# A change to a kernel

A Trainium2 kernel in Tile. Each change is traced through the code before it is run; then its result is given, and at the end why.

## The inputs

From the reference program:

~~~python
D_MODEL = 2048
BATCH = 1
SEQ = 256
DEPTH = 1
CTX_LEN = 256
GRID_W = 64
HEAD_DIM = 64
N_Q_HEADS = D_MODEL // (2 * HEAD_DIM)
N_KV_HEADS = N_Q_HEADS // 4
ATTN_WIDTH = N_Q_HEADS * HEAD_DIM
KV_WIDTH = N_KV_HEADS * HEAD_DIM
POOL_WINDOWS = (2, 4, 8, 16)
POOL_GROUPS = len(POOL_WINDOWS)
POOL_WIDTH = D_MODEL - ATTN_WIDTH
POOL_GROUP_DIM = POOL_WIDTH // POOL_GROUPS
MIX_WIDTH = ATTN_WIDTH + POOL_WIDTH
IN_WIDTH = ATTN_WIDTH + 2 * KV_WIDTH + POOL_WIDTH
D_FF = 4 * D_MODEL
WINDOW = 128
BLOCK = 128
ROPE_BASE = 10000.0
N_MOD = 6
EPS = 1e-6
NEG_INF = -1e30
HEAD_DIM_2 = 128
N_HEADS = 4
BRANCH_WIDTH = N_HEADS * HEAD_DIM_2
N_BRANCHES = 4
DIFF_DIM = HEAD_DIM_2 // 2
IDX_HEADS = 16
IDX_DIM = 64
TOPK_MAX = 256
DILATED_CONFIGS = ((128, 1), (512, 4), (2048, 16))
N_BUCKETS = 32
MAX_DISTANCE = 2048
BLOCK_Q = 128
RMS_EPS = 1e-6
N_BIAS_HEADS = 3 * N_HEADS
QKV_COLS = 3 * BRANCH_WIDTH
IN_OFFSETS = tuple(int(o) for o in np.cumsum(IN_SIZES)[:-1])
def setup_inputs(seed=0):
    out = dict(first_inputs(seed))
    for name, value in second_inputs(seed + 1).items():
        if name != "x":
            out[name + "_2"] = value
    return out
def setup_inputs(seed=0):
    import zlib
    import numpy as np
    out = dict(_drawn_inputs(seed))
    spreads = {}
    factors = {'ctx': 2.785,
     'norm_attn_w': 8.0,
     'norm_mlp_w': 4.705,
     'attn_sink': 8.0,
     'diff_lq1_2': 200.0,
     'diff_lk1_2': 6.645,
     'diff_lq2_2': 45.368,
     'diff_lk2_2': 14.811,
     'diff_subln_w_2': 4.587}
    for name, (base, spread) in spreads.items():
        noise = np.random.default_rng([zlib.crc32(name.encode()), seed]).standard_normal(out[name].shape)
        drawn = base * np.exp(spread * noise) if base else spread * noise
        out[name] = jnp.asarray(drawn.astype(out[name].dtype))
    for name, factor in factors.items():
        out[name] = (out[name] * factor).astype(out[name].dtype)
    return out
~~~

## The kernel

This version passes the check below. Parts that the changes do not touch are left out, as marked.

~~~python
from collections import deque
from contextlib import ExitStack
import concourse.bass as bass
import concourse.tile as tile
from concourse import mybir
from concourse._compat import with_exitstack
FP32 = mybir.dt.float32
F32R = mybir.dt.float32r
AF = mybir.ActivationFunctionType
OP = mybir.AluOpType
AX = mybir.AxisListType
PSUM = bass.MemoryType.PSUM
DRAM = bass.MemoryType.DRAM
D = 2048
T = 256
EPS = 1e-6
NEG = -1e30
# ... lines 18 to 25 stand in the diff
C2_TRI, C2_CNT, C2_CAUSAL, C2_SCORE, C2_N = 0, 256, 512, 768, 1024
Z0, GATE0, DSA0, IDXQ0, IDXK0, FOX0, FOXF0, DIFF0, DIL0 = 0, 2048, 10240, 11776, 12800, 12880, 14416, 14420, 15956
@with_exitstack
def two_blocks_kernel(ctx: ExitStack, tc: tile.TileContext, I, out: bass.AP):
    nc = tc.nc
    ctx.enter_context(tc.manual_schedule())
    V, S, G, PE = nc.vector, nc.scalar, nc.gpsimd, nc.tensor
    const = ctx.enter_context(tc.tile_pool(name="const", bufs=1))
    raw_p = ctx.enter_context(tc.tile_pool(name="raw", bufs=RAW))
    w_p = ctx.enter_context(tc.tile_pool(name="w", bufs=5))
    xr = ctx.enter_context(tc.tile_pool(name="xr", bufs=8))
    nat = ctx.enter_context(tc.tile_pool(name="nat", bufs=1))
    dram = ctx.enter_context(tc.tile_pool(name="scratch", bufs=1, space=DRAM))
    ps_p = ctx.enter_context(tc.tile_pool(name="ps", bufs=1, space=PSUM))
    banks = {"acc": 4, "ada": 1, "b": 3}
    def bank(shape, name="bk", tag="b"):
        return ps_p.tile(shape, FP32, tag=tag, name=name, bufs=banks[tag])
    def xtile(tag, dt=F32R, shape=(128, 4, 256)):
        return xr.tile(list(shape), dt, tag=tag, name="x" + tag)
    def act(out_, in_, func=AF.Copy, **kw):
        S.activation(out=out_, in_=in_, func=func, **kw)
    def sub_lo(lo, full, hi):
        V.tensor_tensor(out=lo, in0=full, in1=hi.bitcast(FP32), op=OP.subtract)
    def bc(ap, shape):
        return ap.to_broadcast(shape)
    hp, lp, cq = deque(), deque(), deque()
    ctx_on = [False]
    def step(q):
        while q:
            try:
                next(q[0])
                return True
            except StopIteration:
                q.popleft()
        return False
    lp_rate, due = [1.0], [0.0]
    def beside(w):
        due[0] += w
        while due[0] >= 1:
            due[0] -= 1
            step(lp)
    def tick():
        if not step(hp) and ctx_on[0]:
            step(cq)
        beside(lp_rate[0])
    def drain(q):
        while step(q):
# ... lines 73 to 75 left out
    AHEAD = 3
    extra = dict(pool=None, until=0, live=0, main=0)
    from_extra, with_issue = set(), {}
    w_units, wtiles = [], {}
    accs = {}
    after_item, g_part = {}, []
# ... lines 82 to 93 left out
    def issue():
# ... lines 95 to 97 left out
        if items[i][1] is None:
# ... lines 99 to 112 left out
        if i in with_issue:
            with_issue.pop(i)()
        if it[0] == "w":
            _, parts, kt, n = it
            v = r[:, 0:kt * n].rearrange("p (k n) -> p k n", k=kt)
            for src, c0, c1 in parts:
                nc.sync.dma_start(v[:, :, c0:c1], src.rearrange("(k p) n -> p k n", p=128))
# ... lines 120 to 126 left out
    def prep():
# ... lines 128 to 132 left out
        while i not in raws:
            issue()
        r = raws[i]
        if it[0] == "w":
            _, parts, kt, n = it
            kh = kt // 2
            wh = w_p.tile([128, kh, n], F32R, tag="wh", name="wh")
            wl = w_p.tile([128, kh, n], F32R, tag="wl", name="wl")
            src = r[h] if parts is None else r[:, h * kh:(h + 1) * kh, :]
            act(wh, src)
            sub_lo(wl, src, wh)
            wtiles[i, h] = (wh, wl)
            state["uw"] += 1
            done = h == 1
        elif it[0] == "av":
            _, key, k, _ = it
            rf = r.rearrange("p k n -> p (k n)")
            c = cst[:, k, 0:1]
            if not g_part:
                g_part.append(extra["pool"].tile([128, 2048], FP32, tag="raw", name="g_part", bufs=RAW_EXTRA))
                V.tensor_scalar(g_part[0], rf, c, None, op0=OP.mult)
            else:
                for h_ in range(2):
                    s_ = slice(1024 * h_, 1024 * h_ + 1024)
                    V.scalar_tensor_tensor(out=g_part[0][:, s_], in0=rf[:, s_], scalar=c, in1=g_part[0][:, s_],
                                           op0=OP.mult, op1=OP.add)
            done = True
        else:
            kind, key, k, _ = it
            n_k = 4 if kind == "ak" else FILL if key == ("g", 5) else 16
            n = r.shape[2]
            if k == 0:
                accs[key] = bank([128, n], "adab", "ada")
            for j in range(4):
# ... lines 167 to 173 stand in the diff
        if done:
            raws.pop(i)
            if it[1] is None:
                return
            extra["live" if i in from_extra else "main"] -= 1
            issue()
# ... lines 180 to 182 left out
    def ahead(n=AHEAD):
        while n and state["uw"] < min(w_used[0] + AHEAD, len(w_units)) and not (
                state["hold"] is not None and state["up"] >= state["hold"] and next_kind() != "w"):
            prep()
            n -= 1
    def take(i, h, n=AHEAD):
        w_used[0] += 1
        while (i, h) not in wtiles:
            prep()
        ahead(n)
        return wtiles.pop((i, h))
    def mm3(acc, xs, wh, wl, first, last):
        hi, lo = xs
        PE.matmul(out=acc, lhsT=hi, rhs=wh, start=first, stop=False)
        PE.matmul(out=acc, lhsT=hi, rhs=wl, start=False, stop=False)
        PE.matmul(out=acc, lhsT=lo, rhs=wh, start=False, stop=last)
    def use_item(i, k0, klast, pairs, ticks=True):
        kt = items[i][2]
        kh = kt // 2
        for h in range(2):
            wh, wl = take(i, h)
            for j in range(kh):
                k = k0 + h * kh + j
                for acc, lhs in pairs:
                    mm3(acc, lhs(k), wh[:, j], wl[:, j], k == 0, k == klast)
            if ticks:
                tick()
    def new_acc(n=512):
        return bank([128, n], "acc", "acc")
    def block(idx, lhs, n=512):
        a = [new_acc(n) for _ in range(2)]
# ... lines 214 to 220 left out
    def pair(order, lhs, before=None):
        acc = [[new_acc() for _ in range(2)] for _ in range(2)]
        n = max(g for _, g, _ in order)
        for e, g, i in order:
            if before:
                before(g)
            use_item(i, 4 * g, 4 * n + 3, [(acc[e][t], (lambda k, t=t: lhs(k, t))) for t in range(2)])
        return acc
# ... lines 229 to 233 left out
    def w_block(w, r0, c0, kts=16, n=512):
        return [add_w("w", [(w[r0 + 512 * g:r0 + 512 * (g + 1), c0:c0 + n], 0, n)], 4, n) for g in range(kts // 4)]
    w_ada, w_in, w_out = I["w_ada"][0], I["w_in"][0], I["w_out"][0]
    w_up, w_down = I["w_mlp_up"][0], I["w_mlp_down"][0]
    w_in2, w_out2 = I["w_in_2"][0], I["w_out_2"][0]
    w_br = I["w_branch_2"][0]
    COLS = {"q0": 0, "q1": 512, "kv": 1024, "u0": 1536, "u1": 2048}
    win_blk = {}
    GROUPS = ((0, 2), (2, 2), (4, 4), (8, 4), (12, 4))
    LAST = len(GROUPS) - 1
    def ada_k(chunk, g, k):
        k0, n = GROUPS[g]
        c = chunk * D + k0 * 128
        add_direct("ak", ("col", chunk, g), k, w_ada[512 * k:512 * (k + 1), c:c + n * 128])
    ada_q, KINDS = deque(), []
    for key, chunk in (("g", 2), ("mod", 4), ("mod", 3)):
        for k in range(16):
            ada_q.append(((key, chunk), k, w_ada[128 * k:128 * (k + 1), chunk * D:(chunk + 1) * D]))
    def ada_n(n):
        for _ in range(n):
            if ada_q:
                add_direct(KINDS.pop(0) if KINDS else "an", *ada_q.popleft())
# ... lines 256 to 259 left out
    IN_ORDER = (("q0", "q1", "u0", "u1", "kv"),) * LAST + (("kv", "u0", "u1", "q0", "q1"),)
    for g, (k0, n) in enumerate(GROUPS):
        nxt = [(c, g + 1, k) for c in range(2) for k in range(4)] if g < LAST else []
        for nm in IN_ORDER[g]:
            win_blk[nm, g] = add_w("w", [(w_in[128 * k0:128 * (k0 + n), COLS[nm]:COLS[nm] + 512], 0, 512)], n, 512)
            for _ in range(2):
                if nxt:
                    ada_k(*nxt.pop(0))
                elif g == LAST and len(ada_q) > 48 - ADA_IN:
                    ada_n(1)
    wo_blk = {}
    def add_wo(n, g):
        wo_blk[n, g] = add_w("w", [(w_out[512 * g:512 * (g + 1), 512 * n:512 * n + 512], 0, 512)], 4, 512)
# ... lines 273 to 279 stand in the diff
                add_wo(n + e, g)
                ada_n(ADA_REST)
    assert not ada_q
    up_blk, down_blk, fill_unit = {}, {}, []
    for k in range(16):
        ada_q.append((("g", 5), k, w_ada[128 * k:128 * (k + 1), 5 * D:6 * D]))
    KINDS.extend(["an"] * FILL + ["av"] * (16 - FILL))
# ... lines 287 to 291 left out
    for c in range(4):
        for n in range(4):
            up_blk[c, n] = []
            for e, g in BOTH if c + n == 0 else [] if c == 0 and n == 1 else [(0, g) for g in range(4)]:
                up_blk[c, n].append((e, g, wtile(w_up, 512 * g, c * 2048 + (n + e) * 512)))
                if c:
                    count[0] += 1
                    ada_n(count[0] % 2)
                elif n + g + e == 0:
                    fill_unit.append(len(units))
                    ada_n(FILL)
        for n in range(4):
            down_blk[c, n] = [wtile(w_down, c * 2048 + 512 * g, n * 512) for g in range(4)]
    assert not ada_q
    def pair_w(w, r0, c0, c1, order):
        return [(e, g, wtile(w, r0 + 512 * g, (c0, c1)[e])) for e, g in order]
    in2 = {}
    for nm, c0, nb in (("dsa", DSA0, 3), ("sm", 0, 0), ("idx", IDXQ0, 2), ("fox", FOX0, 3), ("diff", DIFF0, 3),
                       ("dil", DIL0, 3), ("z", Z0, 4)):
        if nm == "sm":
            in2["sm"] = [add_w("w", None, 16, 84)]
        else:
            if nm == "dsa":
                in2["dsa", 0] = pair_w(w_in2, 0, c0, c0 + 512, LATE)
            for j in range(2 if nm == "dsa" else 0, nb):
                in2[nm, j] = w_block(w_in2, 0, c0 + 512 * j)
    br_blk = {}
    for n in range(4):
        for b in range(4):
            in2["gate", b, n] = w_block(w_in2, 0, GATE0 + b * D + n * 512)
            br_blk[b, n] = [add_w("w", [(w_br[b, :, n * 512:(n + 1) * 512], 0, 512)], 4, 512)]
    wo2_blk = [pair_w(w_out2, 0, 0, 512, LATE), *(w_block(w_out2, 0, 512 * n) for n in (2, 3))]
    narrow = []
    def ahead_of(i):
        return narrow
    ident = const.tile([128, 128], FP32, name="ident")
# ... lines 328 to 336 stand in the diff
    extra.update(pool=b1, until=up_blk[1, 0][0][2])
    for _ in range(2):
        issue()
    xn = nat.tile([128, 2, D], FP32, tag="n1", name="xn")
    cn = nat.tile([128, 2, D], FP32, tag="n2", name="cn")
    def load_x(t):
        def f():
            nc.sync.dma_start(xn[:, t], I["x"][0, t * 128:(t + 1) * 128, :])
        return f
    def load_ctx(t):
        def f():
            nc.sync.dma_start(cn[:, t], I["ctx"][0, t * 128:(t + 1) * 128, :])
        return f
# ... lines 350 to 360 stand in the diff
    with_issue[win_blk["u0", 0]] = load_ctx(1)
    for _ in range(RAW + RAW_EXTRA - 2):
        issue()
    sink = b1.tile([128, 8, 2, 2], FP32, name="sink", bufs=1)
    a = I["attn_sink"]
    sink1 = b1.tile([128, 16], FP32, name="sink1", bufs=1)
    G.dma_start(sink1, bass.AP(tensor=a.tensor, offset=a.offset, ap=[[0, 128], [1, 16]]))
    gb = {}
    def gate_bias(chunk):
        gb[chunk] = b1.tile([128, 512], FP32, tag="gb", name="gb", bufs=1)
        G.memset(gb[chunk], 0.0)
        a = I["b_ada"]
        for n in range(4):
            G.dma_start(gb[chunk][32 * n:32 * n + 1, :], bass.AP(tensor=a.tensor, offset=a.offset + chunk * D + n * 512,
# ... lines 375 to 390 stand in the diff
    bt = const.tile([128, 96], FP32, name="bt")
    naw, nmw, fnw, nw2, psc = (vt[:, a:b] for a, b in ((0, 16), (16, 32), (32, 48), (48, 64), (64, 72)))
    fnw2c = const.tile([128, 16], FP32, name="fnw2c")
    def vectors():
        bk = bank([128, 4, 128])
        PE.transpose(bk[:, 0, 0:72], vrows, ident[0:72, 0:72])
        PE.transpose(bk[:, 1, 0:96], brows, ident[0:96, 0:96])
        V.tensor_copy(out=vt, in_=bk[:, 0, 0:72])
        V.tensor_copy(out=bt, in_=bk[:, 1, 0:96])
        V.tensor_tensor(out=fnw2c, in0=fnw, in1=nw2, op=OP.mult)
    gate_bias(2)
    identr = b1.tile([128, 128], F32R, name="identr", bufs=1)
    V.tensor_copy(out=identr, in_=ident)
    maskr = b1.tile([128, 2, 128], F32R, name="maskr", bufs=1)
    mask = b1.tile([128, 2, 128], FP32, tag="p", name="mask")
    G.dma_start(mask, I["mask"])
    V.tensor_copy(out=maskr, in_=mask)
    sink8 = b1.tile([128, 8, 2, 2], FP32, name="sink8", bufs=1)
    V.tensor_copy(out=sink, in_=bc(sink1.rearrange("p (a e) -> p a e", e=2)[:, :, None, :], [128, 8, 2, 2]))
    V.tensor_scalar(sink8, sink, 8.0, None, op0=OP.mult)
    def rstd_of(ss, n, name, width=D):
        r = const.tile([128, n], FP32, tag="rstd", name=name, bufs=6)
        V.tensor_scalar(r, ss, 1.0 / width, EPS, op0=OP.mult, op1=OP.add)
        G.tensor_tensor(out=r, in0=r, in1=half_neg[:, 0:n], op=OP.pow)
        return r
    def squares(x2d, ss_col, pool, j=None):
        if j is None:
            j = pool.tile([128, 512], FP32, tag="rm", name="junk")
        act(j, x2d, AF.Square, accum_out=ss_col)
    ss0 = const.tile([128, 4, 4], FP32, name="ss0")
    sum0 = const.tile([128, 4], FP32, name="sum0")
    def first_norm(src, t, i):
        for q in range(4):
            squares(src[:, t, q * 512:(q + 1) * 512], ss0[:, i, q:q + 1], b1)
        V.tensor_reduce(out=sum0[:, i:i + 1], in_=ss0[:, i], axis=AX.X, op=OP.add)
# ... lines 426 to 433 left out
    sh_col = const.tile([128, 16, 2], FP32, name="sh_col")
    sc_col = const.tile([128, 16, 2], FP32, name="sc_col")
    shm_col = const.tile([128, 16], FP32, name="shm_col")
    scm_col = const.tile([128, 16], FP32, name="scm_col")
# ... lines 438 to 440 left out
        V.scalar_tensor_tensor(out=lo, in0=src, scalar=sc, in1=hi.bitcast(FP32), op0=OP.mult, op1=OP.subtract)
    def affine(src, hi, lo, pr, k0, sc, sh):
        v = b1.tile([128, 2, 256], FP32, tag="v", name="v")
        for j in range(2):
            k = k0 + 2 * pr + j
# ... lines 446 to 448 left out
    cq.append(ctx_norm())
    def first_cols(rows, chunk, g):
        if chunk == 0:
            colbs[g] = bank([128, 2, 4, 2], "colb")
        hp.append(first_cols_post(rows, chunk, g, colbs[g]))
        if chunk == 1:
            hp.append(h_group(g, 0))
            cq.append(h_group(g, 1))
    def first_cols_post(rows, chunk, g, colb):
        k0, n = GROUPS[g]
        for m in range(n):
            PE.matmul(out=colb[:, chunk, m, :], lhsT=rows[:, m * 128:(m + 1) * 128], rhs=c1[:, C1_SEL:C1_SEL + 2],
                      start=True, stop=True)
        s = slice(k0, k0 + n)
        b = bc(bt[:, 16 * chunk + k0:16 * chunk + k0 + n, None], [128, n, 2])
        if chunk == 0:
            V.tensor_tensor(out=sh_col[:, s], in0=colb[:, 0, 0:n], in1=b, op=OP.add)
        else:
            V.tensor_tensor(out=sc_col[:, s], in0=colb[:, 1, 0:n], in1=b, op=OP.add)
            V.scalar_tensor_tensor(out=sc_col[:, s], in0=sc_col[:, s], scalar=1.0,
                                   in1=bc(naw[:, s, None], [128, n, 2]), op0=OP.add, op1=OP.mult)
        yield
    def mod_cols(rows, chunk):
        bk = bank([128, 4, 4], "colr")
        for m in range(4):
            PE.matmul(out=bk[:, m, :], lhsT=rows[:, m * 128:(m + 1) * 128], rhs=ident[:, 0:128:32], start=True, stop=True)
        dst = shm_col if chunk == 3 else scm_col
        V.tensor_tensor(out=dst.rearrange("p (j m) -> p m j", j=4), in0=bk,
                        in1=bt[:, 16 * chunk:16 * chunk + 16].rearrange("p (j m) -> p m j", j=4), op=OP.add)
        if chunk == 4:
# ... lines 479 to 491 stand in the diff
        k0, n = GROUPS[g]
        hi, lo = xtile(tag), xtile(tag)
        for pr in range(n // 2):
            bk = bank([128, 2, 256])
            for j in range(2):
                k = k0 + 2 * pr + j
                for t in range(2):
                    PE.transpose(bk[:, j, t * 128:(t + 1) * 128], src[:, t, k * 128:(k + 1) * 128], ident)
            affine(bk, hi, lo, pr, k0, sc_col[:, :, w], sh_col[:, :, w])
            dst += [(hi[:, 2 * pr + j], lo[:, 2 * pr + j]) for j in range(2)]
            yield
    proj = {}
    def emit_until(i):
        while units[state["up"]][0] < i:
            prep()
    def in_block(nm, g, more=False):
        i = win_blk[nm, g]
# ... lines 509 to 522 stand in the diff
                        k = h * n // 2 + j
                        hi, lo = w[k0 + k]
                        mm3(a[2 * iw + t], (hi[:, s], lo[:, s]), wh[:, j], wl[:, j], k == 0, k == n - 1)
                        if more:
                            tick()
                    tick()
        for (nm_, t), ac in zip(keys, a):
            if nm_ not in proj:
                proj[nm_] = xtile("R" if nm_ in ("kv", "kvc") else "X", FP32, (128, 2, 512))
# ... lines 532 to 537 left out
    drain(hp)
    emit_until(win_blk["q0", 0])
    for _ in range(2):
        prep()
    while len(hx) < 2:
        step(hp)
    for g in range(LAST):
        for nm in IN_ORDER[g]:
            if g == 0 and nm == CTX_AT:
                ctx_on[0] = True
            in_block(nm, g)
    cos = [c1[:, C1_COS + 64 * t:C1_COS + 64 * (t + 1)] for t in range(2)]
    sin = [c1[:, C1_SIN + 64 * t:C1_SIN + 64 * (t + 1)] for t in range(2)]
    def rope(ps, nh, t, tag):
        m = b1.tile([128, 512], FP32, tag="rm", name="rm")[:, 0:nh * 64]
# ... lines 553 to 555 left out
        for b in range(2):
            V.tensor_tensor(out=m5[:, :, :, b, :], in0=p5[:, :, :, 1 - b, :],
                            in1=bc(s4[:, None, :, b, :], [128, nh, 2, 16]), op=OP.mult)
        yield
        V.tensor_tensor(out=p3, in0=p3, in1=bc(cos[t][:, None, :], [128, nh, 64]), op=OP.mult)
        yield
        for a in range(nh // 4):
            r = b1.tile([128, 4, 2, 64], FP32, tag=tag, name="dup")
            hs = slice(4 * a, 4 * a + 4)
            V.tensor_tensor(out=r, in0=bc(p3[:, hs, None, :], [128, 4, 2, 64]), in1=bc(m3[:, hs, None, :], [128, 4, 2, 64]),
# ... lines 566 to 568 left out
    for t in range(2):
        G.dma_start(x1[:, t], I["x"][0, t * 128:(t + 1) * 128, :])
    KH, KL = [], []
    QS = []
    def dup_t(dst, src):
        PE.transpose(dst, src.rearrange("p b d -> p (b d)"), ident)
    def k_post(j):
# ... lines 576 to 578 left out
        else:
            kr = b1.tile([128, 4, 2, 64], FP32, tag="p", name="dup")
            V.tensor_copy(out=kr, in_=bc(proj["kvc"][:, j - 2, 0:256].rearrange("p (h d) -> p h d", h=4)[:, :, None, :],
                                         [128, 4, 2, 64]))
            yield
        for _ in range(LAGK):
            yield
        bk = bank([128, 4, 128])
# ... lines 587 to 593 left out
    def q_post(qb, t):
# ... lines 595 to 599 left out
        for _ in range(LAG):
            yield
        for a, r in enumerate(rs[-2:]):
            bk = bank([128, 4, 128])
# ... lines 604 to 611 left out
    def pool(a):
        un = proj[f"u{a}"]
        pm, pw = (xtile("X", FP32, (128, 2, 2, 256)) for _ in range(2))
        G.dma_start(pm, I["pool_mat"][2 * a:2 * a + 2].rearrange("g (k p) t -> p g k t", p=128))
        G.dma_start(pw, I["pool_w"][0, 2 * a:2 * a + 2].rearrange("g (k p) d -> p g k d", p=128))
# ... lines 617 to 619 left out
        for g in range(2):
            bk = bank([128, 2, 256])
# ... lines 622 to 625 left out
            pt = b1.tile([128, 2, 256], FP32, tag="p", name="pt")
# ... lines 627 to 629 left out
        for g in range(2):
            bk = bank([128, 2, 256])
# ... lines 632 to 642 left out
    for _ in range(2):
        KH.append(xtile("R", shape=(128, 2, 512)))
        KL.append(xtile("R", shape=(128, 2, 512)))
    for j in (2, 0, 3, 1):
        hp.append(k_post(j))
    vn = [proj[nm][:, t, 256:512] for nm in ("kv", "kvc") for t in range(2)]
    for a in range(2):
        in_block(f"u{a}", LAST, True)
        hp.append(pool(a))
    in_block("q0", LAST, True)
    QS.append(nat.tile([128, 16, 256], F32R, tag="n2", name="QS"))
    for t in range(2):
        hp.append(q_post(0, t))
    in_block("q1", LAST, True)
    while "pool" not in done:
        step(hp)
    lp.extend(hp)
    hp.clear()
    for t in range(2):
        lp.append(q_post(1, t))
    negm = b1.tile([128, 32], FP32, name="negm", bufs=1)
    psum_ = b1.tile([128, 32], FP32, name="psum_", bufs=1)
    esk = b1.tile([128, 32], FP32, name="esk", bufs=1)
    rcp = b1.tile([128, 32], FP32, name="rcp", bufs=1)
    sinkf, sink8f = (e.rearrange("p a t e -> p (a t e)") for e in (sink, sink8))
    def attn1():
        sb, pb, ob, fin = {}, {}, {}, []
        for u in range(32 + 4):
            if u < 32:
                h, t = 2 * (u // 4) + u % 2, u // 2 % 2
                g = h // 4
                s = bank([128, 512], "s", "acc")
# ... lines 675 to 679 left out
                mx = b1.tile([128, 1], FP32, tag="mx", name="mx")
                V.tensor_reduce(out=mx, in_=s, axis=AX.X, op=OP.max)
                V.tensor_scalar(negm[:, u:u + 1], mx, sink8f[:, u:u + 1], -0.125, op0=OP.max, op1=OP.mult)
                p = b1.tile([128, 512], FP32, tag="p", name="p")
# ... lines 684 to 688 left out
            if 0 <= w < 32 and w % 2 == 1:
                pair_, t = w // 4, w // 2 % 2
                g = pair_ // 2
                if t == 0:
                    ob[pair_] = bank([128, 2, 2, 128], "o")
# ... lines 694 to 698 left out
                if t == 1:
# ... lines 700 to 704 left out
                    rw = b1.tile([128, 2, 2, 64], FP32, tag="v", name="rw")
                    V.tensor_copy(out=rw, in_=bc(rcp[:, c].rearrange("p (t e) -> p t e", t=2)[:, :, :, None], [128, 2, 2, 64]))
                    o = b1.tile([128, 2, 128], FP32, tag="v", name="o")
# ... lines 708 to 710 left out
            if 0 <= u - 1 < 32:
                p = sb.pop(u - 1)
                bk = bank([128, 4, 128])
                for j in range(4):
                    PE.transpose(bk[:, j, :], p[:, j * 128:(j + 1) * 128], ident)
                pt = b1.tile([128, 4, 128], FP32, tag="pt", name="pt")
# ... lines 717 to 722 left out
            if fin and fin[0][3] < u:
                pair_, rw, o, _ = fin.pop()
                bk = ob.pop(pair_)
                for t in range(2):
                    PE.transpose(bk[:, 1, t, :], rw[:, t].rearrange("p e d -> p (e d)"), ident)
                V.tensor_tensor(out=o, in0=o, in1=bk[:, 1], op=OP.mult)
                if pair_ % 4 == 0:
                    mx_hi[pair_ // 4], mx_lo[pair_ // 4] = xtile("X"), xtile("X")
                hi, lo = (e[pair_ // 4][:, pair_ % 4] for e in (mx_hi, mx_lo))
                o = o.rearrange("p t n -> p (t n)")
# ... lines 733 to 750 stand in the diff
            V.tensor_tensor(out=o, in0=a[t], in1=g, op=OP.mult)
            V.tensor_tensor(out=xs, in0=xs, in1=o, op=OP.add)
            if square:
                squares(xs, ss1[:, t, n:n + 1], b1)
# ... lines 755 to 765 stand in the diff
                    for t in range(2):
                        mm3(a[t], fm(k, t), wh[:, j], wl[:, j], k == 8, k == 15)
                        beside(LP1)
                    if next_kind() == "an" and items[units[state["up"]][0]][0] == "an":
                        prep()
                        beside(LP1 * 1.4)
            while next_kind() == "an":
# ... lines 773 to 779 stand in the diff
    state["hold"] = fill_unit[0]
    xTs = []
    def x1_t(n):
        xt = xtile("R", FP32)
        xTs.append(xt)
        yield
        for pr in range(2):
            bk = bank([128, 2, 256])
            for j in range(2):
                for t in range(2):
                    c = n * 512 + (2 * pr + j) * 128
                    PE.transpose(bk[:, j, t * 128:(t + 1) * 128], x1[:, t, c:c + 128], ident)
            for j in range(2):
                k = 4 * n + 2 * pr + j
                act(xt[:, 2 * pr + j], bk[:, j], scale=scm_col[:, k:k + 1])
            yield
    for n in (0, 2):
        acc = [[new_acc() for _ in range(2)] for _ in range(2)]
        for g in (0, 1):
# ... lines 799 to 807 stand in the diff
    rs1 = rstd_of(sum1, 2, "rs1")
    while next_kind() == "an":
        prep()
    state["hold"] = None
    drain(hp)
    gate_bias(5)
    hm_hi, hm_lo = [], []
    rsb = bank([128, 256], "rsb")
    for t in range(2):
        dg = b1.tile([128, 128], FP32, tag="v", name="dg")
        V.tensor_scalar(dg, ident, rs1[:, t:t + 1], None, op0=OP.mult)
        PE.matmul(out=rsb[:, t * 128:(t + 1) * 128], lhsT=ones, rhs=dg, start=True, stop=True)
    def hm_group(n):
        hi, lo = xtile("X"), xtile("X")
        for pr in range(2):
            y = xTs[n][:, 2 * pr:2 * pr + 2]
            V.tensor_tensor(out=y, in0=y, in1=bc(rsb[:, None, :], [128, 2, 256]), op=OP.mult)
# ... lines 825 to 836 left out
    def have_hm(g):
        while len(hm_hi) <= g:
            assert step(hp)
    for n in range(4):
        hp.append(hm_group(n))
    macc = nat.tile([128, 2, D], FP32, tag="n2", name="macc")
    ss2 = const.tile([128, 2, 4], FP32, name="ss2")
    x2_hi, x2_lo = [], []
    def up_post(rs, hi, lo):
        for pr in range(2):
            bk = bank([128, 2, 256])
            for j in range(2):
                for t in range(2):
                    PE.transpose(bk[:, j, t * 128:(t + 1) * 128], rs[t][:, (2 * pr + j) * 128:(2 * pr + j + 1) * 128], ident)
            v = b1.tile([128, 2, 256], FP32, tag="v", name="v")
# ... lines 852 to 855 left out
    def x2_group(n):
        hi, lo = xtile("X"), xtile("X")
        yield
        for pr in range(2):
            bk = bank([128, 2, 256])
            for j in range(2):
                k = 4 * n + 2 * pr + j
                for t in range(2):
                    PE.transpose(bk[:, j, t * 128:(t + 1) * 128], x1[:, t, k * 128:(k + 1) * 128], ident)
# ... lines 865 to 870 left out
    relb = const.tile([32, 12], FP32, name="relb")
    dist_row = dram.tile([12, 383], FP32, name="dist_row")
    dist_bias = dram.tile([12, 128, 383], FP32, name="dist_bias")
    def dist_tables():
        G.dma_start(relb, I["rel_bias_2"])
        hot, vec = (b1.tile([128, 512], FP32, tag="rm", name=nm) for nm in ("hot", "vec"))
        G.dma_start(hot[0:32, 0:384], I["bucket_hot"])
        G.dma_start(vec[0:12, 0:384], I["dist_mask"])
        for _ in range(8):
            yield
        bk = bank([128, 384], "bias")
        PE.matmul(out=bk[0:12, :], lhsT=relb, rhs=hot[0:32, 0:384], start=True, stop=True)
        vec = vec[0:12, 0:384]
        V.tensor_tensor(out=vec, in0=bk[0:12, :], in1=vec, op=OP.add)
        for _ in range(2):
            yield
        G.dma_start(dist_row, vec[:, 0:383])
        yield
    def repeat(h):
        def f():
            nc.sync.dma_start(dist_bias[h], bass.AP(tensor=dist_row.tensor, offset=dist_row.offset + h * 383, ap=[[0, 128], [1, 383]]))
        return f
    for h in range(12):
        with_issue[down_blk[1, 0][0] + h] = repeat(h)
    fh = lhs_of(hm_hi, hm_lo)
# ... lines 896 to 903 stand in the diff
                both = pair(up_blk[c, n], fh, have_hm)
            a = both[n] if c == 0 and n < 2 else block([i for _, _, i in up_blk[c, n]], fh)
            rs = []
            for t in range(2):
                r = b1.tile([128, 512], FP32, tag="p", name="r")
                act(r, a[t], AF.Relu)
                rs.append(r)
            hi, lo = xtile("R"), xtile("R")
# ... lines 912 to 922 stand in the diff
                    act(m, a[t])
                elif c < 3:
                    V.tensor_tensor(out=m, in0=a[t], in1=m, op=OP.add)
                else:
                    xs = x1[:, t, n * 512:(n + 1) * 512]
# ... lines 928 to 930 left out
                    squares(xs, ss2[:, t, n:n + 1], b1)
            if c == 3:
                hp.append(x2_group(n))
    x2 = x1
    r12 = const.tile([128, 2], FP32, name="r12")
# ... lines 936 to 938 left out
    b2 = b2_stack.enter_context(tc.tile_pool(name="b2", bufs=2, reuse_waits="tile"))
    for h in range(2):
        narrow.append(b2.tile([128, 8, 84], FP32, tag="T", name="narrow"))
        for c0, n, at in ((IDXK0, 80, 0), (FOXF0, 4, 80)):
            G.dma_start(narrow[h][:, :, at:at + n], w_in2[1024 * h:1024 * h + 1024, c0:c0 + n].rearrange("(k p) n -> p k n", p=128))
    def wt(shape, name="w"):
        return b2.tile(list(shape), FP32, tag="w", name=name, bufs=6)
    def row_piece(r, vec, q):
        G.dma_start(r, bass.AP(tensor=vec.tensor, offset=vec.offset + q * 512, ap=[[0, 128], [1, 512]]))
        return r
    sum2 = const.tile([128, 2], FP32, name="sum2")
    V.tensor_reduce(out=sum2, in_=ss2, axis=AX.X, op=OP.add)
    rs2 = rstd_of(sum2, 2, "rs2")
    rows2 = [row_piece(wt([128, 512], "row"), I["final_norm_w"], q) for q in range(4)]
# ... lines 953 to 963 left out
        V.tensor_reduce(out=sum1, in_=ss1, axis=AX.X, op=OP.add)
        rs3 = rstd_of(sum1, 2, "rs3")
        V.tensor_tensor(out=r12, in0=rs2, in1=rs3, op=OP.mult)
        yield
    hp.append(x2_finish())
    c2 = b2.tile([128, C2_N], FP32, name="c2", bufs=1)
    G.dma_start(c2, I["c2"])
# ... lines 971 to 973 left out
    a = I["diff_subln_w_2"]
    G.dma_start(sw8, bass.AP(tensor=a.tensor, offset=a.offset, ap=[[0, 128], [1, 128]]))
    lqk = b2.tile([128, 4, 64], FP32, name="lqk", bufs=1)
    for i, nm in enumerate(("diff_lq1_2", "diff_lk1_2", "diff_lq2_2", "diff_lk2_2")):
        a = I[nm]
        G.dma_start(lqk[:, i], bass.AP(tensor=a.tensor, offset=a.offset, ap=[[0, 128], [1, 64]]))
    fb = b2.tile([128, 4], FP32, name="fb", bufs=1)
    a = I["fox_b_f_2"]
    G.dma_start(fb, bass.AP(tensor=a.tensor, offset=a.offset, ap=[[0, 128], [1, 4]]))
# ... lines 983 to 990 left out
        V.tensor_tensor(out=lam[:, 2:3], in0=lam[:, 0:1], in1=lam[:, 1:2], op=OP.subtract)
        V.tensor_scalar(lam[:, 3:4], lam[:, 2:3], 0.8 - 0.6, None, op0=OP.add)
        yield
    hp.append(tables())
    def bias_tile(h0):
        t = b2.tile([128, 4, 256], FP32, tag="T", name="T")
        G.dma_start(t, bass.AP(tensor=dist_bias.tensor, offset=dist_bias.offset + h0 * 128 * 383 + 127,
# ... lines 998 to 1001 left out
    def ensure(*names):
        for nm in names:
            while nm not in done:
                assert step(lp), nm
    def qk_post(nats, dst):
        yield
        for pr in range(2):
            bk = bank([128, 2, 256])
            for j in range(2):
                for t in range(2):
                    c = (2 * pr + j) * 128
                    PE.transpose(bk[:, j, t * 128:(t + 1) * 128], nats[t][:, c:c + 128], ident)
            if pr:
                act(dst[:, 2:4], bk)
            else:
                V.tensor_copy(out=dst[:, 0:2], in_=bk)
            yield
    def proj_t(idx, a=None, names=()):
# ... lines 1020 to 1027 left out
        dst = xtile("R", FP32)
        hp.append(qk_post(nats, dst))
        return dst
    ready = []
    def drain_r12():
        if not ready:
            drain(hp)
            ready.append(1)
    def proj_v(idx, *names):
        a = block(idx, f2)
        ensure(*names)
        dst = xtile("R", FP32, (128, 2, 512))
        for t in range(2):
            act(dst[:, t], a[t], scale=r12[:, t:t + 1])
        return dst
    def have_x2(g):
        while len(x2_hi) <= g:
            assert step(hp)
    def qkv(nm, names=((), ())):
        a = pair(in2[nm, 0], f2, have_x2) if nm == "dsa" else (None, None)
        QT[nm] = proj_t(in2[nm, 0], a[0], names[0])
# ... lines 1049 to 1052 left out
    def raw_scores(nm, u, part=None):
# ... lines 1054 to 1065 left out
        V.scalar_tensor_tensor(out=L, in0=s, scalar=scale, in1=b, op0=OP.mult, op1=OP.add)
# ... lines 1067 to 1069 left out
        V.tensor_reduce(out=st[:, 0, 0:nh], in_=L, axis=AX.X, op=OP.max)
# ... lines 1071 to 1079 left out
        bk = bank([128, 4, 128])
# ... lines 1081 to 1108 left out
    def store(b):
        def f(u, x):
            nm, pt, r = x
# ... lines 1112 to 1123 left out
    def dsa(qi, ki, w4):
        drain(hp)
# ... lines 1126 to 1165 left out
    def fox(f_nat):
        drain(hp)
        f = b2.tile([128, 5, 8], FP32, name="f", bufs=1)
        x, u, s, s2, ls = (f[:, i] for i in range(5))
        V.tensor_tensor(out=x.rearrange("p (t h) -> p t h", t=2), in0=f_nat, in1=bc(fb[:, None, :], [128, 2, 4]), op=OP.add)
        V.tensor_scalar(u, x, -1.0, None, op0=OP.mult)
        V.tensor_tensor(out=u, in0=u, in1=x, op=OP.max)
        act(u, u, AF.Exp, scale=-1.0)
        V.tensor_scalar(x, x, 0.0, None, op0=OP.min)
        V.tensor_scalar(s, u, 2.0, None, op0=OP.add)
        V.reciprocal(out=s, in_=s)
        V.tensor_tensor(out=s, in0=s, in1=u, op=OP.mult)
        V.tensor_tensor(out=s2, in0=s, in1=s, op=OP.mult)
# ... lines 1179 to 1183 left out
        V.scalar_tensor_tensor(out=ls, in0=ls, scalar=-2.0, in1=s, op0=OP.mult, op1=OP.mult)
        V.tensor_tensor(out=ls, in0=ls, in1=x, op=OP.add)
# ... lines 1186 to 1190 left out
        cq = b2.tile([128, 2, 4], FP32, name="cq", bufs=1)
        bk = bank([128, 2, 4])
        PE.matmul(out=bk[:, 0], lhsT=tri, rhs=ls[:, 0:4], start=True, stop=True)
        PE.matmul(out=bk[:, 1], lhsT=allones, rhs=ls[:, 0:4], start=True, stop=False)
        PE.matmul(out=bk[:, 1], lhsT=tri, rhs=ls[:, 4:8], start=False, stop=True)
        V.tensor_copy(out=cq, in_=bk)
# ... lines 1197 to 1209 left out
        V.tensor_tensor(out=a0, in0=a0, in1=bc(c2[:, None, C2_CAUSAL + 128:C2_CAUSAL + 256], [128, 4, 128]), op=OP.add)
        V.tensor_tensor(out=a1, in0=a1, in1=bc(c2[:, None, C2_CAUSAL:C2_CAUSAL + 256], [128, 4, 256]), op=OP.add)
# ... lines 1212 to 1216 left out
    def diff():
        drain(hp)
# ... lines 1219 to 1273 left out
    def dil():
        drain(hp)
# ... lines 1276 to 1292 left out
    for h in range(2):
        wh, wl = take(in2["sm"][0], h)
# ... lines 1295 to 1306 left out
        bk = bank([128, 2, 84])
# ... lines 1308 to 1315 left out
        bk = bank([128, 256])
# ... lines 1317 to 1336 left out
        bk = bank([128, 2, 256])
# ... lines 1338 to 1347 left out
    for b, nm in enumerate(("dsa", "fox", "diff", "dil")):
# ... lines 1349 to 1367 left out
    drain(hp)
# ... lines 1369 to 1401 left out
        V.tensor_tensor(out=xs, in0=a[t], in1=xs, op=OP.add)
# ... lines 1403 to 1406 left out
        V.tensor_reduce(out=sum2[:, t:t + 1], in_=ss2[:, t], axis=AX.X, op=OP.add)
        r = rstd_of(sum2[:, t:t + 1], 1, "rs4")
        xs = x2[:, t, 3 * 512:]
        V.tensor_tensor(out=xs, in0=xs, in1=w_row[3], op=OP.mult)
# ... lines 1411 to 1429 left out
        for h, (wh, wl) in enumerate(halves):
# ... lines 1431 to 1440 left out
def _constants():
# ... lines 1442 to 1446 left out
    ident = np.eye(128, dtype=f)
    c1 = np.zeros((128, C1_N), f)
# ... lines 1449 to 1501 left out
~~~

## The check

Each version is built for the chip and then run in the instruction-level simulator with its race detector on. The run must end, and the outputs must be finite and agree with the reference within bounds. A version can fail by a data race, a semaphore race, a deadlock, NaN or inf, wrong values, a read of memory that it has not written, or a refusal by the build. The simulator fills memory that was never written with NaN and refuses most reads of bytes that still belong to an earlier tile. Tile gives a tile its slot at its first write; tiles of one tag take their slots in the order in which the code first writes them, while other ready work may be reordered; a deadlock over slots is found when the kernel is built. The race detector takes semaphore waits and drains, with what follows from them, as order. Queue order serves between TensorE's matmuls and transposes, except in the row-tile case below; on another engine it does not order a compute instruction's write after an earlier compute instruction's read, whatever the distance. It also counts as data races, when nothing orders them, two engines on one PSUM bank and 32-partition quadrant, reads included; two matmuls from different row tiles of one tiling mode into one bank and quadrant; and two Pool instructions in which different Q7 cores both read or both write the same 16 partitions, the cores being counted from each operand's start partition. A wait on an engine's compute instruction covers its earlier compute instructions. Most reads of SBUF or PSUM bytes last written under another tensor's name are refused, padding included.

## Change 1, to the kernel above

~~~diff
--- before.py
+++ after.py
@@ -18,8 +18,8 @@
 LOWEST = -3e38
 TAKEN = -3.4e38
 RAW, RAW_EXTRA = 3, 2
-CTX_AT = "u0"
-FILL, ADA_IN, ADA_POOL, ADA_REST = 4, 10, 4, 1
+CTX_AT = "q1"
+FILL, ADA_IN, ADA_POOL, ADA_REST = 4, 10, (6, 4, 4, 4, 4, 4, 4, 2), 1
 LP1, LAG, LAGK = 1.1, 3, 2
 RATES = (1.2, 1.2, 1.2, 1.0)
 C1_COS, C1_SIN, C1_SEL, C1_N = 0, 128, 256, 258
@@ -167,7 +167,7 @@
                 PE.matmul(out=accs[key][32 * j:32 * j + 32, :], lhsT=cst[:, 4 * k + j if kind == "ak" else k, :],
                           rhs=r[:, j, :], start=k == 0, stop=k == n_k - 1)
             if k == n_k - 1:
-                rows = b1.tile([128, 512], FP32, tag="rows", name="rows", bufs=2)[:, 0:n]
+                rows = b1.tile([128, 512], FP32, tag="rows", name="rows", bufs=1)[:, 0:n]
                 act(rows, accs.pop(key))
                 after_item[key[0]](rows, *key[1:])
             done = True
@@ -273,7 +273,7 @@
     for n in range(4):
         for g in (2, 3):
             add_wo(n, g)
-            ada_n(ADA_POOL)
+            ada_n(ADA_POOL[2 * n + g - 2])
     for n in (0, 2):
         for g in (0, 1):
             for e in (0, 1):
@@ -328,9 +328,9 @@
     nc.sync.dma_start(ident, I["ident"])
     b1_stack = ctx.enter_context(ExitStack())
     b1 = b1_stack.enter_context(tc.tile_pool(name="b1", bufs=2, reuse_waits="tile"))
-    def rows_of(dst, r0, nm, n):
+    def rows_of(dst, r0, nm, n, q=S):
         a = I[nm]
-        S.dma_start(dst[r0:r0 + n, :], bass.AP(tensor=a.tensor, offset=a.offset, ap=[[128, n], [1, 128]]))
+        q.dma_start(dst[r0:r0 + n, :], bass.AP(tensor=a.tensor, offset=a.offset, ap=[[128, n], [1, 128]]))
     crows = b1.tile([32, 128], FP32, name="crows", bufs=1)
     rows_of(crows, 0, "c", 16)
     rows_of(crows, 16, "c_ctx", 16)
@@ -350,11 +350,17 @@
     c1 = b1.tile([128, C1_N], FP32, name="c1", bufs=1)
     vrows = b1.tile([72, 128], FP32, name="vrows", bufs=1)
     brows = b1.tile([96, 128], FP32, name="brows", bufs=1)
-    rows_of(brows, 0, "b_ada", 96)
-    S.dma_start(c1, I["c1"])
+    half_neg = const.tile([128, 8], FP32, name="half_neg")
+    G.memset(half_neg, -0.5)
+    warm = b1.tile([128, 1], FP32, name="warm", bufs=1)
+    act(warm, half_neg[:, 0:1], AF.Sigmoid)
+    cst = b1.tile([128, 16, 32], FP32, name="cst", bufs=1)
+    G.memset(cst, 0.0)
+    rows_of(brows, 0, "b_ada", 96, G)
+    G.dma_start(c1, I["c1"])
     for r0, nm, n in ((0, "norm_attn_w", 16), (16, "norm_mlp_w", 16), (32, "final_norm_w", 16), (48, "norm_w_2", 16),
                       (64, "pool_scale", 8)):
-        rows_of(vrows, r0, nm, n)
+        rows_of(vrows, r0, nm, n, G)
     with_issue[2] = load_x(0)
     with_issue[3] = load_x(1)
     with_issue[win_blk["q1", 0]] = load_ctx(0)
@@ -375,16 +381,10 @@
                                                                  ap=[[512, 1], [1, 512]]))
     ones = const.tile([128, 128], FP32, name="ones")
     G.memset(ones, 1.0)
-    half_neg = const.tile([128, 8], FP32, name="half_neg")
-    G.memset(half_neg, -0.5)
-    warm = b1.tile([128, 1], FP32, name="warm", bufs=1)
-    act(warm, half_neg[:, 0:1], AF.Sigmoid)
     bk = bank([128, 32])
     PE.transpose(bk, crows, ident[0:32, 0:32])
     sg = b1.tile([128, 32], FP32, name="sg", bufs=1)
     act(sg, bk, AF.Sigmoid)
-    cst = b1.tile([128, 16, 32], FP32, name="cst", bufs=1)
-    G.memset(cst, 0.0)
     V.tensor_tensor(out=cst[:, :, 0:2].rearrange("p k c -> p c k"), in0=bk.rearrange("p (c k) -> p c k", c=2),
                     in1=sg.rearrange("p (c k) -> p c k", c=2), op=OP.mult)
     vt = const.tile([128, 72], FP32, name="vt")
@@ -479,13 +479,25 @@
             V.scalar_tensor_tensor(out=dst, in0=dst, scalar=1.0, in1=nmw, op0=OP.add, op1=OP.mult)
         yield
     g_rows, colbs = {}, {}
+    gate_rows = {c: dram.tile([4, 512], FP32, name=f"gate{c}") for c in (2, 5)}
     after_item["col"] = first_cols
     after_item["mod"] = lambda rows, chunk: hp.append(mod_cols(rows, chunk))
+    stored = set()
+    def store_gate(chunk):
+        stored.add(chunk)
+        for n in range(4):
+            G.dma_start(gate_rows[chunk][n:n + 1, :], gb[chunk][32 * n:32 * n + 1, :])
+    def gate_row(chunk, n):
+        g = b1.tile([128, 512], FP32, tag="gt", name="g", bufs=1)
+        a = gate_rows[chunk]
+        G.dma_start(g, bass.AP(tensor=a.tensor, offset=a.offset + n * 512, ap=[[0, 128], [1, 512]]))
+        return g
     def g_done(rows, chunk):
-        g_rows[chunk] = rows
         if chunk == 2:
             V.tensor_tensor(out=gb[2], in0=rows, in1=gb[2], op=OP.add)
-            g_rows[2] = gb[2]
+            store_gate(2)
+        else:
+            g_rows[chunk] = rows
     after_item["g"] = g_done
     def h_group(g, w):
         src, dst, tag = ((xn, hx, "X"), (cn, hc, "R"))[w]
@@ -509,14 +521,16 @@
         k0, n = GROUPS[g]
         who = (hx, hc) if nm == "kv" else (hx,)
         a, keys = [], []
-        for h in range(2):
-            wh, wl = take(i, h)
-            for iw, w in enumerate(who):
-                while len(w) < k0 + n:
-                    assert step((hp, cq)[iw])
-                if h == 0:
-                    a += [new_acc() for _ in range(2)]
-                    keys += [(("kvc" if iw else nm), t) for t in range(2)]
+        ws = {}
+        for iw, w in enumerate(who):
+            while len(w) < k0 + n:
+                assert step((hp, cq)[iw])
+            a += [new_acc() for _ in range(2)]
+            keys += [(("kvc" if iw else nm), t) for t in range(2)]
+            for h in range(2):
+                if not iw:
+                    ws[h] = take(i, h)
+                wh, wl = ws[h]
                 for j in range(n // 2):
                     for t in range(2):
                         s = slice(t * 128, (t + 1) * 128)
@@ -733,18 +747,9 @@
                 act(hi, o)
                 sub_lo(lo, o, hi)
                 yield
-    def g_row(chunk, n):
-        bk = bank([128, 512], "grow")
-        PE.matmul(out=bk, lhsT=bc(ident[:, 32 * n:32 * n + 1], [128, 128]), rhs=g_rows[chunk], start=True, stop=chunk == 2)
-        if chunk == 5:
-            PE.matmul(out=bk, lhsT=ones, rhs=g_part[0][:, n * 512:(n + 1) * 512], start=False, stop=True)
-        g = b1.tile([128, 512], FP32, tag="rm", name="g")
-        act(g, bk)
-        return g
     fm = lhs_of(mx_hi, mx_lo)
     ss1 = const.tile([128, 2, 4], FP32, name="ss1")
-    def add_gated(a, n, square):
-        g = g_row(2, n)
+    def add_gated(a, n, square, g):
         for t in range(2):
             o = b1.tile([128, 512], FP32, tag="rm", name="o")
             xs = x1[:, t, n * 512:(n + 1) * 512]
@@ -755,11 +760,14 @@
     lp.append(attn1())
     state["hold"] = 0
     for n in range(4):
+        gate = None
         a = [new_acc() for _ in range(2)]
         for g in (2, 3):
             i = wo_blk[n, g]
             for h in range(2):
                 wh, wl = take(i, h, 0)
+                if gate is None and 2 in stored:
+                    gate = gate_row(2, n)
                 for j in range(2):
                     k = 4 * g + 2 * h + j
                     ahead(1)
@@ -773,7 +781,7 @@
                 prep()
                 beside(LP1 * 1.4)
             ahead()
-        add_gated(a, n, False)
+        add_gated(a, n, False, gate)
         del a
     while not done["scores"]:
         step(lp)
@@ -799,9 +807,11 @@
             if g:
                 drain(lp)
             for e in range(2):
+                if g:
+                    gate = gate_row(2, n + e)
                 use_item(wo_blk[n + e, g], 4 * g, 7, [(acc[e][t], (lambda k, t=t: fm(k, t))) for t in range(2)])
                 if g:
-                    add_gated(acc[e], n + e, True)
+                    add_gated(acc[e], n + e, True, gate)
                     hp.append(x1_t(n + e))
     sum1 = const.tile([128, 2], FP32, name="sum1")
     V.tensor_reduce(out=sum1, in_=ss1, axis=AX.X, op=OP.add)
@@ -896,8 +906,7 @@
     for c in range(4):
         if c == 1:
             lp.append(dist_tables())
-            V.tensor_tensor(out=gb[5], in0=g_rows[5], in1=gb[5], op=OP.add)
-            g_rows[5] = gb[5]
+            V.tensor_tensor(out=gb[5], in0=g_rows.pop(5), in1=gb[5], op=OP.add)
         h_hi, h_lo = [], []
         for n in range(4):
             if c + n == 0:
@@ -912,11 +921,18 @@
             h_hi.append(hi)
             h_lo.append(lo)
             hp.append(up_post(rs, hi, lo))
+            if c == 3 and n == 0:
+                bk = bank([128, 512], "gsum", "ada")
+                for j in range(4):
+                    PE.matmul(out=bk[32 * j:32 * j + 32, :], lhsT=ones[:, 0:32], rhs=g_part[0][:, 512 * j:512 * j + 512],
+                              start=True, stop=True)
+                V.tensor_tensor(out=gb[5], in0=bk, in1=gb[5], op=OP.add)
+                store_gate(5)
         fd = lhs_of(h_hi, h_lo)
         for n in range(4):
+            if c == 3:
+                g = gate_row(5, n)
             a = block(down_blk[c, n], fd)
-            if c == 3:
-                g = g_row(5, n)
             for t in range(2):
                 m = macc[:, t, n * 512:(n + 1) * 512]
                 if c == 0:
~~~

### Trace

1. Hunks in order.
 - Constants: `CTX_AT` "u0"→"q1"; `ADA_POOL` becomes a tuple of 8.
 - Tag `rows` in b1 goes from 2 slots to 1.
 - `ada_n` indexes the tuple by `2 * n + g - 2`.
 - `rows_of` gains a queue argument; brows, c1 and vrows load from the Pool queue; `half_neg`, `warm` and `cst` with its memset move earlier.
 - `gate_rows`: two DRAM tiles [4,512]; `store_gate`, `gate_row` (tag `gt`, 1 slot, 2 KiB); `g_done` stores chunk 2.
 - `in_block` loops iw outside h and keeps both weight halves in `ws`.
 - `g_row` is removed; `add_gated` takes the gate as an argument.
 - Gate loads enter the wo loops; `g_rows.pop(5)` at c==1.
 - At c==3, n==0 a `gsum` bank (tag `ada`) sums `g_part` into `gb[5]`, which is stored; `gate_row(5, n)` precedes each down block.

2. Ada counts. 6+4·6+2 = 32, equal to the former 8·4. With 10 in the input phase and 8·1 afterwards the sum is 50 against 48 queued, so `assert not ada_q` holds as before. The index runs 0, 1, …, 7.

3. Context start. Is `cn` read before its load is issued? Context work steps only in a tick, after `take`. Trip by trip in group 0: two preps give q0's halves; take q0h0 preps ak, ak, q1h0; take q0h1 preps q1h1, ak, ak; take q1h0 preps u0h0 and u0h1. A prep of u0 requires `issue()` of u0, which runs `load_ctx(1)`; `load_ctx(0)` came with q1. Both loads are thus emitted before the first tick in q1. R tiles: two groups of hi/lo is 4, plus kv and kvc 2, so 6 of 8.

4. One `rows` slot. Does a second `rows` write come ahead of the first one's reader in a way that closes a cycle?
 - Group 0: chunk 0 then chunk 1, four items each. If both are emitted before the queue steps, ACT's second `rows` write waits for PE's `colb` matmuls of chunk 0. These need only the first `rows`, c1 and a bank. The two preps in between put only ACT and V work and a sync load ahead. PE reaches those matmuls, so there is no cycle. The lines before `drain(hp)` are left out.
 - Group 1: chunk 0 rows come in take q0h1, and that block's tick steps `first_cols_post`; chunk 1 rows come in take u0h0, several ticks later.
 - Group 4's columns are read before `hx` can reach its length, long before the g2 rows.

5. `rows` in the gate phase. g2's rows are read at once by V into `gb[2]`. mod 4's rows come at item 32, in the first wo loop, where `hp` is not stepped; its `mod_cols` is emitted at the first tick of `use_item(wo_blk[0, 0])`. mod 3 ends at item 48, placed after wo(3,0), well after that tick. x1_t(0) and x1_t(1) take six ticks, starting in wo(1,1); the seventh, in wo(2,1), reaches mod_cols(3). The four g5 items are prepped later, by `while next_kind() == "an"` after `rs1`, so their rows write follows that reader. The g5 rows then live until `g_rows.pop(5)`; the remaining items are "av" and take no rows. The order is free of a cycle.

6. `in_block` weights. Five slots of `wh`. On kv, take h0 and h1 hold 2 units; `ahead` stops at `w_used + 3`, which is 3 more: 5 in all. The sixth is prepped at the next block's take, after kv's second pass has been emitted, so its slot wait points backwards. No prep sits in `tick`. Accumulators: 2 for hx, 2 for hc, first written in allocation order; 4 slots. Each accumulator still gets k = 0..n-1 in order, with `k == 0` and `k == n - 1` unchanged.

7. Stepping now precedes `take`. Does `assert step(hp)` find h_group(g,0)? Its chunk 1 rows were prepped at u0 of group g-1, before kv. For kv, cq has h_group(g,1) from the same call. The assertion has work to step.

8. Is `gate` ever None in `add_gated`? g2 has 10 items, then 6 after wo(0,2). `hold = 0` stops `ahead` at "an"; the loop preps 4 in g=2 and the `while` at the end of that g finishes the rest. `2 in stored` is then true at g=3, h=0. For n = 1..3 it is true at g=2. The second loop loads at g=1.

9. Gate DRAM path. `store_gate` writes four rows, from partitions 0, 32, 64, 96 of `gb`; `gate_row` reads offset n·512 with step 0 over 128 partitions. The DMA page of the Trainium skill says one queue does not order a read after a write, so a completion wait is needed. The destination is a DRAM pool tile and the read uses `a.tensor`, the same form as `dist_row`, written by Pool and read by sync; Tile tracks accesses to its tiles and supplies the wait. A source may repeat. The `gt` load for n+1 is emitted after `add_gated` n, so its slot wait points to earlier V reads.

10. `gb` has one slot. `gate_bias(5)` memsets after the chunk 2 stores, emitted long before. Every partition of `gb` is zeroed, so the full-width adds read written bytes.

11. `gsum`. "av" items are 12: odd counts 1..23, so c=1 takes 8 and c=2 takes 4, all prepped before c=3's first block is consumed. Each matmul has lhsT [128,32], rhs [128,512], out 32j:32j+32, one bank. By the PSUM page of the Trainium skill the zero region is bank × quadrants written, so four `start=True` in four quadrants do not clear each other. They share a row tile. The `ada` slot's earlier user was read by ACT. V takes one PSUM input and `gb[5]` from SBUF. Row 32n gets bias + four k terms + column sum over `g_part` for k = 4..15: the old value.

12. Startup moves. `cst` is zeroed before V writes columns 0:2; `half_neg` precedes `warm`. vrows receives 16·4+8 = 72 rows, brows 96. PSUM and DMA rules are met: Pool touches only SBUF and DRAM. Space: `rows` loses 2 KiB, `gt` adds 2 KiB.

13. Weighing. No fault is found. The riskiest new access is the single `rows` slot shared by deferred readers; the tick inside `use_item` and `while next_kind() == "an"` after `rs1` close it. The DRAM gate read is next, closed by the tracked tile. The forecast is that the version passes.

Verdict before the run: it passes the check (chance of passing: 82 in 100).

### Result

The version passed the check. It also gave the right result on a Trainium2 chip.

## Why change 1 passed

A near version produced NaN or inf:

~~~text
NonfiniteError: gate2_175 has 65536 nan elements, 100%
~~~

From that version to this one:

~~~diff
--- before.py
+++ after.py
@@ -20,5 +20,5 @@
 RAW, RAW_EXTRA = 3, 2
 CTX_AT = "q1"
-FILL, ADA_IN, ADA_POOL, ADA_REST = 4, 10, 4, 1
+FILL, ADA_IN, ADA_POOL, ADA_REST = 4, 10, (6, 4, 4, 4, 4, 4, 4, 2), 1
 LP1, LAG, LAGK = 1.1, 3, 2
 RATES = (1.2, 1.2, 1.2, 1.0)
@@ -274,5 +274,5 @@
         for g in (2, 3):
             add_wo(n, g)
-            ada_n(ADA_POOL)
+            ada_n(ADA_POOL[2 * n + g - 2])
     for n in (0, 2):
         for g in (0, 1):
@@ -483,5 +483,7 @@
     after_item["col"] = first_cols
     after_item["mod"] = lambda rows, chunk: hp.append(mod_cols(rows, chunk))
+    stored = set()
     def store_gate(chunk):
+        stored.add(chunk)
         for n in range(4):
             G.dma_start(gate_rows[chunk][n:n + 1, :], gb[chunk][32 * n:32 * n + 1, :])
@@ -759,5 +761,5 @@
     state["hold"] = 0
     for n in range(4):
-        gate = gate_row(2, n)
+        gate = None
         a = [new_acc() for _ in range(2)]
         for g in (2, 3):
@@ -765,4 +767,6 @@
             for h in range(2):
                 wh, wl = take(i, h, 0)
+                if gate is None and 2 in stored:
+                    gate = gate_row(2, n)
                 for j in range(2):
                     k = 4 * g + 2 * h + j
~~~

The weakest point is the first gate load: `gate_row(2, 0)` reads a DRAM tile that only `store_gate(2)` fills. Tile takes dependencies from the order in which the code writes the accesses, so a load coded ahead of its store has nothing to wait for.

The near version called `gate = gate_row(2, n)` at the top of trip n = 0. Chunk 2 needs 16 items. Ten were queued in the input phase and 4 followed `wo_blk[0, 2]`, so the last two came only after `wo_blk[0, 3]`. The load therefore read unwritten bytes, which the simulator fills with NaN. The message fits: `gate2` is the name given to that DRAM tile, and 65536 is 128 × 512, the whole broadcast load.

The moved and guarded load closes it; the tuple brings the store forward. Its first entry, 6, puts all 10 + 6 = 16 items ahead of `wo_blk[0, 3]`, so they are prepped by the end of g = 2. Then `if gate is None and 2 in stored` emits the load at g = 3, h = 0, after the stores. By the printed loop the guard alone, with 4 per block, would still find chunk 2 stored by g = 3, h = 1 at the latest, since each trip of the `j` loop preps a waiting "an" item (not run). The tuple alone would leave the load at the top of the trip, ahead of the store. The rule rests on the code and the simulator's NaN fill.

The trace in hindsight. Step 8 decided it: its `stored` test closes exactly the fault that the near version shows, though step 13 named the `rows` slot and the DRAM wait as riskiest instead.

Step 4 is false in "chunk 1 rows come in take u0h0". Chunk 1's last two items follow u1 in the list; take u0h0 preps only u1h1, and take u0h1 preps those two items. The rows still come after the tick that reads chunk 0's, so the conclusion stands.

Step 8 miscounts in "the loop preps 4 in g=2". By the printed `ahead`, the take of q1's second half already preps three of the six items, so the `j` loop preps the last three and the `while` finds none left; the store still precedes g = 3. Step 3's "only in a tick" is narrower than the code: on kv, `in_block` can also step `cq` in `assert step((hp, cq)[iw])`, but by then both context loads are emitted.

Step 4 leaned on left-out lines before `drain(hp)`. The pass settles for the build that the single `rows` slot makes no deadlock, and for the simulator that the DRAM store and load are ordered; the chip run gave the right result.

To carry over. When a broadcast value moves to a DRAM tile filled by deferred work, count the items that must be emitted before the store and check that the first load stands after it in code order, on the first trip above all.
